# A change to a kernel

A Trainium2 kernel in Tile. Each change is traced through the code before it is run; then its result is given, and at the end why.

## The inputs

From the reference program:

~~~python
D_MODEL = 1024
BATCH = 1
SEQ = 512
DEPTH = 1
D_RNN = 512
RNN_BLOCKS = 8
RNN_BLOCK_DIM = D_RNN // RNN_BLOCKS
CONV_WIDTH = 4
LRU_C = 8.0
N_HEADS = 8
N_KV = 2
HPG = N_HEADS // N_KV
HEAD_DIM = 64
D_ATTN = N_HEADS * HEAD_DIM
D_MIX = D_RNN + D_ATTN
KV_W = N_KV * HEAD_DIM
CMP_LEN = 32
CMP_STRIDE = 16
CMP_HIDDEN = 256
SLC_BLK = 64
SLC_TOPN = 16
WIN = 512
WIN_Q_BLK = 128
SLC_Q_BLK = 64
FORCE_SCORE = 1.0e4
ROPE_THETA = 500000.0
ROPE_DIM = HEAD_DIM // 4
D_FF = -(-8 * D_MODEL // (3 * 256)) * 256
EPS = 1e-6
IN_SIZES = (D_RNN, D_RNN, D_ATTN, KV_W, KV_W, KV_W, KV_W, KV_W, KV_W, 3 * N_HEADS)
D_IN = sum(IN_SIZES)
SPLIT_POINTS = tuple(int(v) for v in np.cumsum(IN_SIZES)[:-1])
kernel_name = "hymba_rglru_nsa_hybrid"
~~~

The reference program's inputs, by name, type and shape:

~~~text
x: float32 [1, 512, 1024]
positions: int32 [1, 512]
attn_norm_w: float32 [1, 1024]
w_in: float32 [1, 1024, 2328]
conv_w: float32 [1, 4, 512]
conv_b: float32 [1, 512]
gate_a_w: float32 [1, 8, 64, 64]
gate_a_b: float32 [1, 512]
gate_x_w: float32 [1, 8, 64, 64]
gate_x_b: float32 [1, 512]
lru_lambda: float32 [1, 512]
q_norm_w: float32 [1, 64]
k_norm_w: float32 [1, 64]
cmp_pos: float32 [1, 32, 64]
cmp_k_w1: float32 [1, 2048, 256]
cmp_k_w2: float32 [1, 256, 64]
cmp_v_w1: float32 [1, 2048, 256]
cmp_v_w2: float32 [1, 256, 64]
rnn_out_norm_w: float32 [1, 512]
attn_out_norm_w: float32 [1, 512]
w_out: float32 [1, 1024, 1024]
ffn_norm_w: float32 [1, 1024]
w_gate: float32 [1, 1024, 2816]
w_up: float32 [1, 1024, 2816]
w_down: float32 [1, 2816, 1024]
~~~

## The kernel

This version passes the check below. Parts that the changes do not touch are left out, as marked.

~~~python
import math
from contextlib import ExitStack
import numpy as np
import concourse.bass as bass
import concourse.tile as tile
from concourse import mybir
from concourse._compat import with_exitstack
from concourse.masks import make_identity
F32 = mybir.dt.float32
F32R = mybir.dt.float32r
BF16 = mybir.dt.bfloat16
I32 = mybir.dt.int32
# ... lines 13 to 15 left out
PSUM = bass.MemoryType.PSUM
P = 128
T = 512
D = 1024
DF = 2816
NT = T // P
KC = D // P
HD = 64
NCMP = 31
CST = 16
CLEN = 32
HID = 256
EPS = 1e-6
NEG = -1.0e30
INV_FREQ = [float(v) for v in np.power(np.float64(500000.0), -np.arange(8) * 2.0 / 16.0).astype(np.float32)]
GELU_C0 = math.sqrt(2.0 / math.pi)
GELU_C1 = GELU_C0 * 0.044715
TWO_PI = 2.0 * math.pi
R_ANW, R_CW, R_CB, R_GA, R_GX, R_LAM, R_RW, R_AW, R_POS = 0, 8, 24, 28, 32, 36, 40, 44, 48
N_ROWS = 64
def _split(v, bits):
    m, e = math.frexp(v)
    return math.ldexp(round(m * (1 << bits)), e - bits)
@with_exitstack
def hybrid_layer(ctx, tc, x, pos, pack, w_in, gate_a, gate_x, qnw, knw, ck1, ck2, cv1, cv2, w_out, fnw, w_gate, w_up, w_down, out):
    nc = tc.nc
    V, S, G, PE = nc.vector, nc.scalar, nc.gpsimd, nc.tensor
# ... lines 43 to 63 stand in the diff
        mm(o, l[0], r[0], start, False)
        mm(o, l[0], r[1], False, False)
        mm(o, l[1], r[0], False, stop)
    def tp(o, i, n=P):
        PE.transpose(o, i, ident[:n, :n])
    def lo_of(o, full, hi):
        V.tensor_tensor(out=o, in0=full, in1=f(hi), op=ALU.subtract)
    def weights(src, a, b):
        raw = wst.tile([P, 1024], F32, tag="raw", bufs=3, name=nm("raw"))
        rv = raw[:, : a * b].rearrange("p (a b) -> p a b", a=a)
        if isinstance(src, list):
            for i, sv in enumerate(src):
                nc.sync.dma_start(out=rv[i * 64 : (i + 1) * 64], in_=sv)
        else:
            nc.sync.dma_start(out=rv, in_=src)
        hi = wst.tile([P, 1024], F32R, tag="whi", name=nm("whi"))
        lo = wst.tile([P, 1024], F32R, tag="wlo", name=nm("wlo"))
        S.copy(hi[:, : a * b], raw[:, : a * b])
        lo_of(lo[:, : a * b], raw[:, : a * b], hi[:, : a * b])
        return [tuple(t[:, : a * b].rearrange("p (a b) -> p a b", a=a)[:, i] for t in (hi, lo)) for i in range(a)]
# ... lines 84 to 91 stand in the diff
    V.tensor_copy(ident_b, ident)
    ones = cst.tile([P, P], F32, name="ones")
    V.memset(ones, 1.0)
    nhalf = cst.tile([P, 16], F32, name="nhalf")
    V.memset(nhalf, -0.5)
    mask_d = cst.tile([P, P], BF16, name="mask_d")
    G.memset(mask_d, 0.0)
    G.affine_select(out=mask_d, in_=mask_d, pattern=[[-1, P]], compare_op=ALU.is_ge, fill=NEG, base=0, channel_multiplier=1)
# ... lines 100 to 106 stand in the diff
    def col(r):
        return par[:, r : r + 1]
    def rsqrt(dst, src, n, w):
        ms = small([P, 16], "ms")[: src.shape[0], :w]
        V.tensor_scalar(ms, src, 1.0 / n, EPS, ALU.mult, ALU.add)
        G.tensor_tensor(out=dst, in0=ms, in1=nhalf[: src.shape[0], :w], op=ALU.pow)
    hTh = per.tile([P, KC, T], F32R, tag="hTh", name="hTh")
# ... lines 114 to 160 stand in the diff
    sb = cst.tile([P, 4], F32, name="sp_b")
    sc_ = cst.tile([P, 4], F32, name="sp_c")
    sd = cst.tile([P, 4], F32, name="sp_d")
    V.tensor_scalar(sb, lam, -1.0, None, ALU.mult)
    V.tensor_tensor(out=sa, in0=lam, in1=sb, op=ALU.max)
    S.activation(sa, sa, AF.Tanh, scale=1.0 / 32.0)
    V.tensor_scalar(sc_, sa, 1.0, None, ALU.add)
    V.reciprocal(sc_, sc_)
    V.tensor_scalar(sa, sa, -1.0, 1.0, ALU.mult, ALU.add)
    V.tensor_tensor(out=sa, in0=sa, in1=sc_, op=ALU.mult)
    for _ in range(4):
        V.tensor_tensor(out=sa, in0=sa, in1=sa, op=ALU.mult)
    V.tensor_scalar(sc_, sa, 2.0, None, ALU.add)
    V.reciprocal(sc_, sc_)
    V.tensor_tensor(out=sa, in0=sa, in1=sc_, op=ALU.mult)
    V.tensor_tensor(out=sc_, in0=sa, in1=sa, op=ALU.mult)
    V.tensor_scalar(sd, sc_, 1.0 / 17.0, 1.0 / 15.0, ALU.mult, ALU.add)
    for j in (13, 11, 9, 7, 5, 3, 1):
        V.tensor_tensor(out=sd, in0=sd, in1=sc_, op=ALU.mult)
        V.tensor_scalar(sd, sd, 1.0 / j, None, ALU.add)
    V.tensor_tensor(out=sd, in0=sd, in1=sa, op=ALU.mult)
    V.tensor_scalar(sb, sb, 0.0, None, ALU.max)
    V.scalar_tensor_tensor(out=sb, in0=sd, scalar=2.0, in1=sb, op0=ALU.mult, op1=ALU.add)
    V.tensor_scalar(sp2, sb, 2.0, None, ALU.mult)
    sp2n = cst.tile([P, 4], F32, name="sp2n")
    V.tensor_scalar(sp2n, sb, -4.0, None, ALU.mult)
    hb = cst.tile([P, 8], F32, name="hb")
    V.tensor_scalar(hb, par[:, R_GA : R_GA + 8], 0.5, None, ALU.mult)
    rwn = cst.tile([P, 4], F32, name="rwn")
    V.tensor_scalar(rwn, par[:, R_RW : R_RW + 4], -0.5, None, ALU.mult)
    gwr = wst.tile([P, 8, P], F32, tag="raw", bufs=3, name="gwr")
    G.memset(gwr, 0.0)
    for j, gsrc in enumerate((gate_a, gate_x)):
# ... lines 194 to 209 stand in the diff
            s = 3 - k
            V.scalar_tensor_tensor(out=c[:, s:], in0=xr[:, : T - s], scalar=col(R_CW + 4 * k + m), in1=c[:, s:], op0=ALU.mult, op1=ALU.add)
        h, l = b2("xch", F32R), b2("xcl", F32R)
# ... lines 213 to 313 stand in the diff
    nc.gpsimd.dma_start(out=kw, in_=knw.to_broadcast([P, HD]))
    V.tensor_scalar(qw, qw, 0.125, None, ALU.mult)
    def normrope(raw, wv, t0, nt, rows=P):
        nh = raw.shape[1]
        sq = b2("sq")[:rows, : nh * HD].rearrange("p (h d) -> p h d", d=HD)
        G.tensor_tensor(out=sq, in0=raw, in1=raw, op=ALU.mult)
        ss = small([P, 8], "ssh")[:rows, :nh]
        V.tensor_reduce(out=ss, in_=sq, axis=AX.X, op=ALU.add)
        rs = small([P, 8], "rsh")[:rows, :nh]
        rsqrt(rs, ss, HD, nh)
        V.tensor_tensor(out=raw, in0=raw, in1=rs.unsqueeze(2).to_broadcast([rows, nh, HD]), op=ALU.mult)
        G.tensor_tensor(out=raw, in0=raw, in1=wv[:rows].unsqueeze(1).to_broadcast([rows, nh, HD]), op=ALU.mult)
        hh = nh // nt
        xa = small([P, 8, 16], "rpa", bufs=2)[:rows, :nh]
        xb = small([P, 8, 16], "rpb", bufs=2)[:rows, :nh]
        for t in range(nt):
            r = raw[:, t * hh : (t + 1) * hh]
            ct = cos16[:rows, t0 + t].rearrange("p a b -> p (a b)").unsqueeze(1).to_broadcast([rows, hh, 16])
            st = [sin16[:rows, t0 + t, j].unsqueeze(1).to_broadcast([rows, hh, 8]) for j in range(2)]
            a_, b_ = xa[:, t * hh : (t + 1) * hh], xb[:, t * hh : (t + 1) * hh]
            V.tensor_tensor(out=a_, in0=r[:, :, 0:16], in1=ct, op=ALU.mult)
# ... lines 335 to 342 stand in the diff
                k = 2 * kk + a
                for t in range(NT):
                    mm3(acc[t][:, :n], hT(k, t * P, (t + 1) * P), ws[a], k == 0, k == KC - 1)
        return acc
    def dup(ap, nh):
        return ap.unsqueeze(2).to_broadcast([ap.shape[0], nh, 2, HD])
    def split_v(src, rt, t, br):
# ... lines 350 to 369 stand in the diff
        g = g2[t][:, 0:256].rearrange("p (j h d) -> p j h d", j=2, d=HD)
        S.activation(kraw[t // 2][:, t % 2, 2:4], g[:, 0], AF.Copy, scale=rt)
        split_v(g[:, 1], rt, t, 1)
        gt = cst.tile([P, 2, 4, 3], F32, name=f"gates{t}")
        rh = small([P, 1], "rh")
        V.tensor_scalar(rh, rt, 0.5, None, ALU.mult)
        gtf = gt.rearrange("p a b c -> p (a b c)")
# ... lines 377 to 411 stand in the diff
            G.memset(kt[:, 504:544], 0.0)
            S.copy(kt[0:64, 0:512], pt[0:64, :])
            S.copy(kt[64:128, 0:511], pt[64:128, 1:512])
            kts.append(kt)
# ... lines 416 to 441 stand in the diff
    for j in range(2):
# ... lines 443 to 449 stand in the diff
            a = b2("a").rearrange("p (l g c) -> p l g c", l=8, g=2)
            for g in range(2):
                src = cmp_in[j][g][:, 16 * u : 16 * u + 512].rearrange("p (c l s) -> p l s c", l=8, s=2) if False else None
                kt = cmp_in[j][g]
                src = kt[:, 16 * u * 0 : 512 + 0].rearrange("p (c l s) -> p l s c", c=CLEN, s=2)[:, :, 0, :] if u == 0 else \
                    kt[:, 16:528].rearrange("p (c l s) -> p l s c", c=CLEN, s=2)[:, :, 0, :]
                V.tensor_tensor(out=a[:, :, g], in0=src, in1=posT[:, 8 * u : 8 * u + 8].unsqueeze(2).to_broadcast([P, 8, CLEN]), op=ALU.add)
# ... lines 457 to 459 left out
        for kk in range(4):
            ws = weights(w1[kk * 512 : (kk + 1) * 512].rearrange("(a p) n -> p a n", p=P), 4, HID)
            for i in range(4):
                l = 4 * kk + i
                u, o = divmod(l, 8)
                st = (ah[u][:, o * 64 : (o + 1) * 64], al[u][:, o * 64 : (o + 1) * 64])
                mm3(ph[:64, :HID], st, ws[i], l == 0, l == 15)
        hz = b2("hz")[:64, :HID]
        hu = b2("hu")[:64, :HID]
        S.copy(hz, ph[:64, :HID])
        G.tensor_tensor(out=hu, in0=hz, in1=hz, op=ALU.mult)
        G.tensor_scalar(hu, hu, GELU_C1, GELU_C0, ALU.mult, ALU.add)
# ... lines 472 to 483 stand in the diff
            kr = small([64, 1, HD], "kr", bufs=1)
            S.copy(kr.rearrange("p a b -> p (a b)"), po[:64, :HD])
            normrope(kr, kw, 4, 1, rows=64)
            kd2 = small([64, 2, 2, HD], "kd2", F32R, bufs=1)
# ... lines 488 to 494 stand in the diff
        else:
            for g in range(2):
                rows = slice(g * CLEN, (g + 1) * CLEN)
# ... lines 498 to 524 stand in the diff
            for g in range(2):
                q = qT[i][g][:, h * P : (h + 1) * P]
                mm(scv[:, h, g], q, kcT[:, 0, g], False, False)
                mm(scv[:, h, g], q, kcT[:, 1, g], False, h == 3 and g == 1)
        sc8 = pc[:, :256].rearrange("p (a c) -> p a c", c=CLEN)
        mx = small([P, 8], "mx")
        V.tensor_reduce(out=mx, in_=sc8, axis=AX.X, op=ALU.max)
        V.tensor_scalar(mx, mx, -1.0e20, None, ALU.max)
        pcs = b2("pcs")[:, :256].rearrange("p (a c) -> p a c", c=CLEN)
        V.tensor_tensor(out=pcs, in0=sc8, in1=mx.unsqueeze(2).to_broadcast([P, 8, CLEN]), op=ALU.subtract)
        S.activation(pcs, pcs, AF.Exp)
        sm = small([P, 8], "sm")
        V.tensor_reduce(out=sm, in_=pcs, axis=AX.X, op=ALU.add)
        V.tensor_scalar(sm, sm, 1.0e-30, None, ALU.max)
        V.reciprocal(sm, sm)
# ... lines 540 to 546 stand in the diff
        S.copy(pch, pt[:64])
# ... lines 548 to 554 stand in the diff
                nmx = small([P, 4], "nmx")
# ... lines 556 to 562 stand in the diff
                        q = qT[i][g][:, h * P : (h + 1) * P]
                        mm(sv[:, hj], q, kh[:, :n], True, False)
                        mm(sv[:, hj], q, kl[:, :n], False, False)
                        mm(sv[:, hj, i * P : nk], ident_b, mask_d, False, True)
                    hs = slice(hb_ * per_bank, (hb_ + 1) * per_bank)
# ... lines 568 to 574 stand in the diff
                V.tensor_scalar(cf, rsum, 1.0e-30, None, ALU.max)
                V.reciprocal(cf, cf)
                V.tensor_tensor(out=cf, in0=cf, in1=gt[:, g, :, 1 + br], op=ALU.mult)
# ... lines 578 to 587 stand in the diff
                    mm3(po, vv, (ph_, pl_), False, br == 1 and j == i)
# ... lines 589 to 610 stand in the diff
            S.activation(xn[hf], x_sb[:, i, hf * 512 : (hf + 1) * 512], AF.Square, accum_out=ss2[:, hf : hf + 1])
        s1 = small([P, 1], "s1")
        V.tensor_tensor(out=s1, in0=ss2[:, 0:1], in1=ss2[:, 1:2], op=ALU.add)
        r2 = small([P, 1], "r2")
# ... lines 615 to 621 stand in the diff
            dh = h2h[:, 4 * hf : 4 * hf + 4, i * P : (i + 1) * P]
# ... lines 623 to 642 stand in the diff
                        l = tuple(w[:, mi * P : (mi + 1) * P] for w in wgt[j][k])
                        mm3(pp[:, :nn], l, (h2h[:, k, a0:a1], h2l[:, k, a0:a1]), k == 0, k == KC - 1)
                h, l = tiles[mi]
                tt = cst.tile([P, 544], F32, tag="misc", name=nm("ft"), bufs=3)[:, :nn]
                S.activation(tt, pg[:, :nn], AF.Tanh, scale=0.5)
                V.scalar_tensor_tensor(out=tt, in0=tt, scalar=1.0, in1=pg[:, :nn], op0=ALU.add, op1=ALU.mult)
                V.scalar_tensor_tensor(out=tt, in0=tt, scalar=0.5, in1=pu[:, :nn], op0=ALU.mult, op1=ALU.mult)
                S.copy(h[:, a0:a1], tt)
                lo_of(l[:, a0:a1], tt, h[:, a0:a1])
# ... lines 652 to 658 stand in the diff
        for kk in range(NK // 2):
            ws = weights(w_down[kk * 256 : (kk + 1) * 256, hf * 512 : (hf + 1) * 512].rearrange("(a p) n -> p a n", p=P), 2, 512)
            for a in range(2):
                k = 2 * kk + a
                if k < NK - TAIL:
                    for t in range(NT):
                        step(k, t, ws[a])
                else:
                    wl[k] = ws[a]
        for t in range(NT):
            for k in range(NK - TAIL, NK):
                step(k, t, wl[k])
            xs = x_sb[:, t, hf * 512 : (hf + 1) * 512]
            V.tensor_tensor(out=xs, in0=accs[t], in1=xs, op=ALU.add)
            nc.sync.dma_start(out=out[t * P : (t + 1) * P, hf * 512 : (hf + 1) * 512], in_=xs)
def kernel(**inputs):
# ... lines 675 to 682 left out
    ins = {
# ... lines 684 to 691 left out
    for name, v in ins.items():
        v = np.ascontiguousarray(v)
        arrays[f"in_{name}_dram"] = v
        args.append(nc.dram_tensor(f"in_{name}_dram", v.shape, mybir.dt.from_np(v.dtype), kind="ExternalInput").ap())
# ... lines 696 to 700 left out
~~~

## The check

Each version is built for the chip and then run in the instruction-level simulator with its race detector on. The run must end, and the outputs must be finite and agree with the reference within bounds. A version can fail by a data race, a semaphore race, a deadlock, NaN or inf, wrong values, a read of memory that it has not written, or a refusal by the build. The simulator fills memory that was never written with NaN and refuses most reads of bytes that still belong to an earlier tile. Tile gives a tile its slot at its first write; tiles of one tag take their slots in the order in which the code first writes them, while other ready work may be reordered; a deadlock over slots is found when the kernel is built. The race detector takes semaphore waits and drains, with what follows from them, as order. Queue order serves between TensorE's matmuls and transposes, except in the row-tile case below; on another engine it does not order a compute instruction's write after an earlier compute instruction's read, whatever the distance. It also counts as data races, when nothing orders them, two engines on one PSUM bank and 32-partition quadrant, reads included; two matmuls from different row tiles of one tiling mode into one bank and quadrant; and two Pool instructions in which different Q7 cores both read or both write the same 16 partitions, the cores being counted from each operand's start partition. A wait on an engine's compute instruction covers its earlier compute instructions. Most reads of SBUF or PSUM bytes last written under another tensor's name are refused, padding included.

## Change 1, to the kernel above

~~~diff
--- before.py
+++ after.py
@@ -43,21 +43,26 @@
     cst = ctx.enter_context(tc.tile_pool(name="cst", bufs=1))
     per = ctx.enter_context(tc.tile_pool(name="per", bufs=1))
     wst = ctx.enter_context(tc.tile_pool(name="wst", bufs=4))
-    big = ctx.enter_context(tc.tile_pool(name="big", bufs=44))
+    big = ctx.enter_context(tc.tile_pool(name="big", bufs=1))
     sml = ctx.enter_context(tc.tile_pool(name="sml", bufs=4))
-    psp = ctx.enter_context(tc.tile_pool(name="psp", bufs=8, space=PSUM))
+    psp = ctx.enter_context(tc.tile_pool(name="psp", bufs=2, space=PSUM))
     cnt = [0]
     def nm(s):
         cnt[0] += 1
         return f"{s}_{cnt[0]}"
-    def bank(s="ps"):
-        return psp.tile([P, 512], F32, tag="ps", name=nm(s))
-    def b2(s, dt=F32):
-        return big.tile([P, 512], dt, tag="big", name=nm(s))
+    SLOTS = {"pers": 22, "yr": 8, "tmp": 14}
+    def bank(s, tag):
+        return psp.tile([P, 512], F32, tag=tag, name=nm(s))
+    def b2(s, dt=F32, tag="tmp"):
+        return big.tile([P, 512], dt, tag=tag, name=nm(s), bufs=SLOTS[tag])
     def small(shape, s, dt=F32, bufs=None):
         return sml.tile(shape, dt, tag=s, name=nm(s), **({} if bufs is None else {"bufs": bufs}))
     def f(ap):
         return ap.bitcast(F32)
+    def after(ins, *prev):
+        for p in prev:
+            tc.add_manual_dep(ins.ins, p.ins.name, mybir.DependencyInfo(mybir.DependencyClass.NoSync, mybir.DependencyReason.DATA), reason="order")
+        return ins
     def mm(o, l, r, start, stop):
         PE.matmul(o, lhsT=l, rhs=r, start=start, stop=stop)
     def mm3(o, l, r, start, stop):
@@ -84,8 +89,12 @@
     x_sb = per.tile([P, NT, D], F32, name="x_sb")
     pk = cst.tile([P, 544], F32, tag="misc", name="pk", bufs=3)[:N_ROWS, :P]
     nc.scalar.dma_start(out=pk, in_=pack)
-    for t in range(NT):
-        (nc.sync if t % 2 == 0 else nc.scalar).dma_start(out=x_sb[:, t], in_=x[t * P : (t + 1) * P])
+    pi = cst.tile([8, P], I32, name="pi")
+    G.memset(pi, 0)
+    def load_x(t):
+        nc.sync.dma_start(out=x_sb[:, t], in_=x[t * P : (t + 1) * P])
+    load_x(0)
+    load_x(1)
     ident = cst.tile([P, P], F32, name="ident")
     make_identity(nc, ident)
     ident_b = cst.tile([P, P], BF16, name="ident_b")
@@ -100,7 +109,7 @@
     mask_x = cst.tile([P, 8, 56], BF16, name="mask_x")
     G.memset(mask_x, 0.0)
     G.affine_select(out=mask_x, in_=mask_x, pattern=[[0, 8], [-CST, 56]], compare_op=ALU.is_ge, fill=NEG, base=24 * CST - (CLEN - 1), channel_multiplier=1)
-    ptp = bank("ptp")
+    ptp = bank("ptp", "t")
     tp(ptp[:, :N_ROWS], pk, N_ROWS)
     par = cst.tile([P, N_ROWS], F32, name="par")
     V.tensor_copy(par, ptp[:, :N_ROWS])
@@ -114,47 +123,98 @@
     hTl = per.tile([P, KC, T], F32R, tag="hTl", name="hTl")
     ssx = cst.tile([P, NT], F32, name="ssx")
     rstd = cst.tile([P, NT], F32, name="rstd")
-    for t in range(NT):
-        for u in range(2):
-            pt = bank("xT")
-            for c in range(4):
-                tp(pt[:, c * P : (c + 1) * P], x_sb[:, t, (4 * u + c) * P : (4 * u + c + 1) * P])
-            for c in range(4):
-                k = 4 * u + c
-                S.activation(hTh[:, k, t * P : (t + 1) * P], pt[:, c * P : (c + 1) * P], AF.Copy, scale=col(R_ANW + k))
-                V.scalar_tensor_tensor(
-                    out=hTl[:, k, t * P : (t + 1) * P], in0=pt[:, c * P : (c + 1) * P], scalar=col(R_ANW + k),
-                    in1=f(hTh[:, k, t * P : (t + 1) * P]), op0=ALU.mult, op1=ALU.subtract)
-    for t in range(NT):
-        jk = b2("jk")
-        jk2 = b2("jk")
-        ss2 = small([P, 2], "ss2")
-        S.activation(jk, x_sb[:, t, :512], AF.Square, accum_out=ss2[:, 0:1])
-        S.activation(jk2, x_sb[:, t, 512:], AF.Square, accum_out=ss2[:, 1:2])
-        V.tensor_tensor(out=ssx[:, t : t + 1], in0=ss2[:, 0:1], in1=ss2[:, 1:2], op=ALU.add)
-    rsqrt(rstd, ssx, D, NT)
+    def x_half(hf):
+        for k in range(0, KC, 2):
+            pt = bank("xT", "st"[(k // 2) % 2])
+            for c in range(2):
+                for t in range(2):
+                    tp(pt[:, (2 * c + t) * P : (2 * c + t + 1) * P], x_sb[:, 2 * hf + t, (k + c) * P : (k + c + 1) * P])
+            for c in range(2):
+                src = pt[:, c * 256 : (c + 1) * 256]
+                hi = hTh[:, k + c, hf * 256 : (hf + 1) * 256]
+                S.activation(hi, src, AF.Copy, scale=col(R_ANW + k + c))
+                V.scalar_tensor_tensor(out=hTl[:, k + c, hf * 256 : (hf + 1) * 256], in0=src, scalar=col(R_ANW + k + c), in1=f(hi), op0=ALU.mult, op1=ALU.subtract)
+    def x_stats():
+        for t in range(NT):
+            jk = b2("jk")
+            jk2 = b2("jk")
+            ss2 = small([P, 2], "ss2")
+            S.activation(jk, x_sb[:, t, :512], AF.Square, accum_out=ss2[:, 0:1])
+            S.activation(jk2, x_sb[:, t, 512:], AF.Square, accum_out=ss2[:, 1:2])
+            V.tensor_tensor(out=ssx[:, t : t + 1], in0=ss2[:, 0:1], in1=ss2[:, 1:2], op=ALU.add)
+        rsqrt(rstd, ssx, D, NT)
     hT = lambda k, lo_, hi_: (hTh[:, k, lo_:hi_], hTl[:, k, lo_:hi_])
-    def proj_cm(c0):
-        acc = [bank("pcm") for _ in range(4)]
-        for kk in range(4):
-            ws = weights(w_in[kk * 256 : (kk + 1) * 256, c0 : c0 + 512].rearrange("(a p) n -> p a n", p=P), 2, 512)
+    def w_in_piece(kk, c0, n):
+        return weights(w_in[kk * 256 : (kk + 1) * 256, c0 : c0 + n].rearrange("(a p) n -> p a n", p=P), 2, n)
+    def proj_cm(c0, tags):
+        acc = [bank("pcm", tags[i]) for i in range(4)]
+        def step(w, k, a0, a1):
+            for m in range(4):
+                l = tuple(p[:, m * P : (m + 1) * P] for p in w)
+                mm3(acc[m][:, a0:a1], l, hT(k, a0, a1), k == 0 and a0 == 0, k == KC - 1)
+        if c0 == 0:
+            x_half(0)
+            ws = w_in_piece(0, c0, 512) + w_in_piece(1, c0, 512)
+            load_x(2)
+            load_x(3)
+            for k in range(4):
+                step(ws[k], k, 0, 256)
+            x_half(1)
+            for k in range(4):
+                step(ws[k], k, 256, 512)
+        for kk in range(2 if c0 == 0 else 0, 4):
+            ws = w_in_piece(kk, c0, 512)
             for a in range(2):
-                k = 2 * kk + a
-                for m in range(4):
-                    l = tuple(w[:, m * P : (m + 1) * P] for w in ws[a])
-                    mm3(acc[m], l, hT(k, 0, T), k == 0, k == KC - 1)
+                step(ws[a], 2 * kk + a, 0, T)
         return acc
     rbc = cst.tile([P, 544], F32, tag="misc", name="rbc", bufs=3)[:, :T]
-    xr_ps = proj_cm(0)
+    xr_ps = proj_cm(0, "aabb")
+    x_stats()
     dgs = []
     for t in range(NT):
         dg = small([P, P], "dg", bufs=2)
         V.tensor_scalar(dg, ident, rstd[:, t : t + 1], None, ALU.mult)
         dgs.append(dg)
-    prb = bank("prb")
+    prb = bank("prb", "s")
     for t in range(NT):
         mm(prb[:, t * P : (t + 1) * P], ones, dgs[t], True, True)
     S.copy(rbc, prb)
+    nc.gpsimd.dma_start(out=pi[0:4, :], in_=pos.rearrange("(t p) -> t p", p=P))
+    cpv = pos.rearrange("(c s) -> s c", s=CST)[CST - 1 : CST, 1:]
+    for g in range(2):
+        nc.gpsimd.dma_start(out=pi[4:5, g * CLEN : g * CLEN + NCMP], in_=cpv)
+    pf = cst.tile([P, 544], F32, tag="misc", name="pf", bufs=3)[:8, :P]
+    V.tensor_copy(pf, pi)
+    ppf = bank("ppf", "t")
+    tp(ppf[:, :8], pf, 8)
+    posf = cst.tile([P, 8], F32, name="posf")
+    V.tensor_copy(posf, ppf[:, :8])
+    ifr = cst.tile([P, 8], F32, name="ifr")
+    for i, v in enumerate(INV_FREQ):
+        V.memset(ifr[:, i : i + 1], v)
+    ang = cst.tile([P, 5, 8], F32, name="ang")
+    V.tensor_tensor(out=ang, in0=posf[:, 0:5].unsqueeze(2).to_broadcast([P, 5, 8]), in1=ifr.unsqueeze(1).to_broadcast([P, 5, 8]), op=ALU.mult)
+    c1 = _split(TWO_PI, 8)
+    c2 = _split(TWO_PI - c1, 11)
+    c3 = float(np.float32(TWO_PI - c1 - c2))
+    MAGIC = 12582912.0
+    cos16 = cst.tile([P, 5, 2, 8], F32, name="cos16")
+    sin16 = cst.tile([P, 5, 2, 8], F32, name="sin16")
+    for quarter, dst in ((0.25, cos16), (0.0, sin16)):
+        kq = small([P, 5, 8], "kq")
+        rd = small([P, 5, 8], "rd")
+        V.tensor_scalar(kq, ang, 1.0 / TWO_PI, quarter, ALU.mult, ALU.add)
+        V.tensor_scalar(kq, kq, MAGIC, None, ALU.add)
+        V.tensor_scalar(kq, kq, MAGIC, None, ALU.subtract)
+        V.scalar_tensor_tensor(out=rd, in0=kq, scalar=-c1, in1=ang, op0=ALU.mult, op1=ALU.add)
+        V.scalar_tensor_tensor(out=rd, in0=kq, scalar=-c2, in1=rd, op0=ALU.mult, op1=ALU.add)
+        V.scalar_tensor_tensor(out=rd, in0=kq, scalar=-c3, in1=rd, op0=ALU.mult, op1=ALU.add)
+        if quarter:
+            V.tensor_scalar(rd, rd, math.pi / 2, None, ALU.add)
+        V.tensor_scalar(rd, rd, 3.1415925, -3.1415925, ALU.min, ALU.max)
+        S.activation(dst[:, :, 0, :], rd, AF.Sin)
+    V.tensor_copy(cos16[:, :, 1, :], cos16[:, :, 0, :])
+    V.tensor_scalar(sin16[:, :, 1, :], sin16[:, :, 0, :], -1.0, None, ALU.mult)
     sp2 = cst.tile([P, 4], F32, name="sp2")
     lam = par[:, R_LAM : R_LAM + 4]
     sa = cst.tile([P, 4], F32, name="sp_a")
@@ -194,16 +254,21 @@
         gv = gsrc.rearrange("(m o) d e -> o d m e", o=2)
         for o in range(2):
             nc.gpsimd.dma_start(out=gwr[o * 64 : (o + 1) * 64, 4 * j : 4 * j + 4, o * 64 : (o + 1) * 64], in_=gv[o])
-    gwh = [b2("gwh", F32R) for _ in range(2)]
-    gwl = [b2("gwl", F32R) for _ in range(2)]
+    gwh = [b2("gwh", F32R, tag="pers") for _ in range(2)]
+    gwl = [b2("gwl", F32R, tag="pers") for _ in range(2)]
     for j in range(2):
         src = gwr[:, 4 * j : 4 * j + 4].rearrange("p a b -> p (a b)")
         S.copy(gwh[j], src)
         lo_of(gwl[j], src, gwh[j])
+    xrs = []
+    for m in range(4):
+        xr = b2("xr", tag="pers")
+        V.tensor_tensor(out=xr, in0=xr_ps[m], in1=rbc, op=ALU.mult)
+        xrs.append(xr)
+    gr_ps = proj_cm(512, "sstt")
     xc, xch, xcl = [], [], []
     for m in range(4):
-        xr = b2("xr")
-        V.tensor_tensor(out=xr, in0=xr_ps[m], in1=rbc, op=ALU.mult)
+        xr = xrs[m]
         c = b2("xc")
         V.tensor_scalar(c, xr, col(R_CW + 12 + m), col(R_CB + m), ALU.mult, ALU.add)
         for k in (2, 1, 0):
@@ -213,101 +278,63 @@
         S.copy(h, c)
         lo_of(l, c, h)
         xc.append(c), xch.append(h), xcl.append(l)
-    gr_ps = proj_cm(512)
-    ge = []
     zs = []
     for m in range(4):
-        z = b2("z")
+        z = b2("z", tag="pers")
         V.tensor_tensor(out=z, in0=gr_ps[m], in1=rbc, op=ALU.mult)
         zs.append(z)
-    vs_, bxs = [], []
+    tgs = []
     for m in range(4):
         tg = []
         for j in range(2):
-            pg = bank("pg")
+            pg = bank("pg", "st"[j])
             mm3(pg, (gwh[j][:, m * P : (m + 1) * P], gwl[j][:, m * P : (m + 1) * P]), (xch[m], xcl[m]), True, True)
-            tt = b2("tg")
+            tt = b2("tg", tag="yr")
             S.activation(tt, pg, AF.Tanh, bias=hb[:, 4 * j + m : 4 * j + m + 1], scale=0.5)
             tg.append(tt)
-        ta, ti = tg
-        v = b2("v")
-        S.activation(v, ta, AF.Tanh, bias=sp2[:, m : m + 1], scale=sp2[:, m : m + 1])
-        e = ta
-        S.activation(e, ta, AF.Exp, bias=sp2n[:, m : m + 1], scale=sp2n[:, m : m + 1])
-        V.scalar_tensor_tensor(out=ti, in0=ti, scalar=1.0, in1=xc[m], op0=ALU.add, op1=ALU.mult)
-        V.tensor_scalar(e, e, 0.5, 0.5, ALU.mult, ALU.add)
-        u = b2("u")
-        V.scalar_tensor_tensor(out=u, in0=v, scalar=1.0, in1=e, op0=ALU.add, op1=ALU.mult)
-        V.scalar_tensor_tensor(out=u, in0=u, scalar=2.0, in1=e, op0=ALU.subtract, op1=ALU.mult)
-        a = e
-        V.scalar_tensor_tensor(out=a, in0=v, scalar=1.0, in1=u, op0=ALU.subtract, op1=ALU.mult)
-        G.tensor_tensor(out=ti, in0=ti, in1=u, op=ALU.mult)
-        vs_.append(v), bxs.append((a, ti))
-        z = zs[m]
-        z2 = b2("z2")
-        G.tensor_tensor(out=z2, in0=z, in1=z, op=ALU.mult)
-        G.tensor_scalar(z2, z2, GELU_C1, GELU_C0, ALU.mult, ALU.add)
-        G.tensor_tensor(out=z2, in0=z2, in1=z, op=ALU.mult)
-        S.activation(z2, z2, AF.Tanh)
-        V.scalar_tensor_tensor(out=z, in0=z2, scalar=1.0, in1=z, op0=ALU.add, op1=ALU.mult)
-        ge.append(z)
-    for m in range(4):
-        S.activation(vs_[m], vs_[m], AF.Sqrt)
-    yrh, yrl = [], []
-    prs = bank("prs")
-    for m in range(4):
-        a, bx = bxs[m]
-        G.tensor_tensor(out=bx, in0=bx, in1=vs_[m], op=ALU.mult)
-        V.tensor_tensor_scan(out=bx, data0=a, data1=bx, initial=0.0, op0=ALU.mult, op1=ALU.add)
-        y = ge[m]
-        V.tensor_tensor(out=y, in0=y, in1=bx, op=ALU.mult)
-        G.tensor_tensor(out=a, in0=y, in1=y, op=ALU.mult)
-        h, l = b2("yrh", F32R), b2("yrl", F32R)
-        S.activation(h, y, AF.Copy, scale=rwn[:, m : m + 1])
-        V.scalar_tensor_tensor(out=l, in0=y, scalar=rwn[:, m : m + 1], in1=f(h), op0=ALU.mult, op1=ALU.subtract)
-        yrh.append(h), yrl.append(l)
-        for t in range(NT):
-            mm(prs[:, t : t + 1], a[:, t * P : (t + 1) * P], ones[:, 0:1], m == 0 and t == 0, m == 3 and t == 3)
+        tgs.append(tg)
+    def recurrence():
+        vs_, bxs, ge, tanhs = [], [], [], []
+        for m in range(4):
+            ta, ti = tgs[m]
+            v = b2("v", tag="pers")
+            S.activation(v, ta, AF.Tanh, bias=sp2[:, m : m + 1], scale=sp2[:, m : m + 1])
+            e = b2("e")
+            S.activation(e, ta, AF.Exp, bias=sp2n[:, m : m + 1], scale=sp2n[:, m : m + 1])
+            bx = b2("bx")
+            V.scalar_tensor_tensor(out=bx, in0=ti, scalar=1.0, in1=xc[m], op0=ALU.add, op1=ALU.mult)
+            V.tensor_scalar(e, e, 0.5, 0.5, ALU.mult, ALU.add)
+            u = b2("u")
+            V.scalar_tensor_tensor(out=u, in0=v, scalar=1.0, in1=e, op0=ALU.add, op1=ALU.mult)
+            V.scalar_tensor_tensor(out=u, in0=u, scalar=2.0, in1=e, op0=ALU.subtract, op1=ALU.mult)
+            V.scalar_tensor_tensor(out=e, in0=v, scalar=1.0, in1=u, op0=ALU.subtract, op1=ALU.mult)
+            G.tensor_tensor(out=bx, in0=bx, in1=u, op=ALU.mult)
+            vs_.append(v), bxs.append((e, bx))
+        for m in range(4):
+            z = zs[m]
+            z2 = b2("z2")
+            G.tensor_tensor(out=z2, in0=z, in1=z, op=ALU.mult)
+            G.tensor_scalar(z2, z2, GELU_C1, GELU_C0, ALU.mult, ALU.add)
+            G.tensor_tensor(out=z2, in0=z2, in1=z, op=ALU.mult)
+            tanhs.append(S.activation(z2, z2, AF.Tanh))
+            V.scalar_tensor_tensor(out=z, in0=z2, scalar=1.0, in1=z, op0=ALU.add, op1=ALU.mult)
+            ge.append(z)
+        for m in range(4):
+            after(S.activation(vs_[m], vs_[m], AF.Sqrt), *tanhs)
+        for m in range(4):
+            a, bx = bxs[m]
+            G.tensor_tensor(out=bx, in0=bx, in1=vs_[m], op=ALU.mult)
+            V.tensor_tensor_scan(out=bx, data0=a, data1=bx, initial=0.0, op0=ALU.mult, op1=ALU.add)
+            y = ge[m]
+            V.tensor_tensor(out=y, in0=y, in1=bx, op=ALU.mult)
+            G.tensor_tensor(out=a, in0=y, in1=y, op=ALU.mult)
+            h, l = b2("yrh", F32R, tag="yr"), b2("yrl", F32R, tag="yr")
+            S.activation(h, y, AF.Copy, scale=rwn[:, m : m + 1])
+            V.scalar_tensor_tensor(out=l, in0=y, scalar=rwn[:, m : m + 1], in1=f(h), op0=ALU.mult, op1=ALU.subtract)
+            yrh.append(h), yrl.append(l)
+            ysq.append(a)
+    yrh, yrl, ysq = [], [], []
     rsr = cst.tile([P, NT], F32, name="rsr")
-    rsqrt(rsr, prs[:, :NT], 4.0 * 512, NT)
-    pi = cst.tile([P, 544], I32, tag="misc", name="pi", bufs=3)[:8, :P]
-    G.memset(pi, 0)
-    nc.gpsimd.dma_start(out=pi[0:4, :], in_=pos.rearrange("(t p) -> t p", p=P))
-    cpv = pos.rearrange("(c s) -> s c", s=CST)[CST - 1 : CST, 1:]
-    for g in range(2):
-        nc.gpsimd.dma_start(out=pi[4:5, g * CLEN : g * CLEN + NCMP], in_=cpv)
-    pf = cst.tile([P, 544], F32, tag="misc", name="pf", bufs=3)[:8, :P]
-    V.tensor_copy(pf, pi)
-    ppf = bank("ppf")
-    tp(ppf[:, :8], pf, 8)
-    posf = cst.tile([P, 8], F32, name="posf")
-    V.tensor_copy(posf, ppf[:, :8])
-    ifr = cst.tile([P, 8], F32, name="ifr")
-    for i, v in enumerate(INV_FREQ):
-        V.memset(ifr[:, i : i + 1], v)
-    ang = cst.tile([P, 5, 8], F32, name="ang")
-    V.tensor_tensor(out=ang, in0=posf[:, 0:5].unsqueeze(2).to_broadcast([P, 5, 8]), in1=ifr.unsqueeze(1).to_broadcast([P, 5, 8]), op=ALU.mult)
-    c1 = _split(TWO_PI, 8)
-    c2 = _split(TWO_PI - c1, 11)
-    c3 = float(np.float32(TWO_PI - c1 - c2))
-    MAGIC = 12582912.0
-    cos16 = cst.tile([P, 5, 2, 8], F32, name="cos16")
-    sin16 = cst.tile([P, 5, 2, 8], F32, name="sin16")
-    for quarter, dst in ((0.25, cos16), (0.0, sin16)):
-        kq = small([P, 5, 8], "kq")
-        rd = small([P, 5, 8], "rd")
-        V.tensor_scalar(kq, ang, 1.0 / TWO_PI, quarter, ALU.mult, ALU.add)
-        V.tensor_scalar(kq, kq, MAGIC, None, ALU.add)
-        V.tensor_scalar(kq, kq, MAGIC, None, ALU.subtract)
-        V.scalar_tensor_tensor(out=rd, in0=kq, scalar=-c1, in1=ang, op0=ALU.mult, op1=ALU.add)
-        V.scalar_tensor_tensor(out=rd, in0=kq, scalar=-c2, in1=rd, op0=ALU.mult, op1=ALU.add)
-        V.scalar_tensor_tensor(out=rd, in0=kq, scalar=-c3, in1=rd, op0=ALU.mult, op1=ALU.add)
-        if quarter:
-            V.tensor_scalar(rd, rd, math.pi / 2, None, ALU.add)
-        V.tensor_scalar(rd, rd, 3.1415925, -3.1415925, ALU.min, ALU.max)
-        S.activation(dst[:, :, 0, :], rd, AF.Sin)
-    V.tensor_copy(cos16[:, :, 1, :], cos16[:, :, 0, :])
-    V.tensor_scalar(sin16[:, :, 1, :], sin16[:, :, 0, :], -1.0, None, ALU.mult)
     qw = cst.tile([P, HD], F32, name="qw")
     kw = cst.tile([P, HD], F32, name="kw")
     nc.gpsimd.dma_start(out=qw, in_=qnw.to_broadcast([P, HD]))
@@ -335,8 +362,8 @@
             V.tensor_tensor(out=b_[:, :, 8:16], in0=r[:, :, 0:8], in1=st[0], op=ALU.mult)
             V.tensor_tensor(out=b_[:, :, 0:8], in0=r[:, :, 8:16], in1=st[1], op=ALU.mult)
         V.tensor_tensor(out=raw[:, :, 0:16], in0=xa, in1=xb, op=ALU.add)
-    def proj_tm(c0, n):
-        acc = [bank("ptm") for _ in range(NT)]
+    def proj_tm(c0, n, tags):
+        acc = [bank("ptm", tags[t]) for t in range(NT)]
         for kk in range(4):
             ws = weights(w_in[kk * 256 : (kk + 1) * 256, c0 : c0 + n].rearrange("(a p) n -> p a n", p=P), 2, n)
             for a in range(2):
@@ -350,20 +377,27 @@
         h, l = vh[t // 2][:, t % 2, br], vl[t // 2][:, t % 2, br]
         S.activation(h, src, AF.Copy, scale=rt)
         V.scalar_tensor_tensor(out=l, in0=src, scalar=rt, in1=f(h), op0=ALU.mult, op1=ALU.subtract)
-    g1 = proj_tm(1536, 512)
-    kraw = [b2("kraw").rearrange("p (t h d) -> p t h d", t=2, d=HD) for _ in range(2)]
-    vh = [b2("vh", F32R).rearrange("p (t b g d) -> p t b g d", t=2, b=2, d=HD) for _ in range(2)]
-    vl = [b2("vl", F32R).rearrange("p (t b g d) -> p t b g d", t=2, b=2, d=HD) for _ in range(2)]
+    g1 = proj_tm(1536, 512, "aabb")
+    kraw = [b2("kraw", tag="pers").rearrange("p (t h d) -> p t h d", t=2, d=HD) for _ in range(2)]
+    vh = [b2("vh", F32R, tag="pers").rearrange("p (t b g d) -> p t b g d", t=2, b=2, d=HD) for _ in range(2)]
+    vl = [b2("vl", F32R, tag="pers").rearrange("p (t b g d) -> p t b g d", t=2, b=2, d=HD) for _ in range(2)]
     cvd = []
     for t in range(NT):
         rt = rstd[:, t : t + 1]
         g = g1[t].rearrange("p (j h d) -> p j h d", j=4, d=HD)
-        kcd = b2("kcd").rearrange("p (j a d) -> p j a d", j=4, d=HD)
+        kcd = b2("kcd", tag="pers").rearrange("p (j a d) -> p j a d", j=4, d=HD)
         S.activation(kcd, dup(g1[t][:, 0:256].rearrange("p (j d) -> p j d", d=HD), 4), AF.Copy, scale=rt)
         cvd.append(kcd)
         S.activation(kraw[t // 2][:, t % 2, 0:2], g[:, 2], AF.Copy, scale=rt)
         split_v(g[:, 3], rt, t, 0)
-    g2 = proj_tm(2048, 280)
+    recurrence()
+    q_ps = proj_tm(1024, 512, "sstt")
+    qraw = []
+    for t in range(NT):
+        rq = b2("qraw")
+        S.activation(rq, q_ps[t], AF.Copy, scale=rstd[:, t : t + 1])
+        qraw.append(rq)
+    g2 = proj_tm(2048, 280, "aabb")
     gates = []
     for t in range(NT):
         rt = rstd[:, t : t + 1]
@@ -377,35 +411,12 @@
         S.activation(gtf, g2[t][:, 256:280], AF.Tanh, scale=rh)
         V.tensor_scalar(gtf, gtf, 0.5, 0.5, ALU.mult, ALU.add)
         gates.append(gt)
-    kd = []
-    for u in range(2):
-        r = kraw[u].rearrange("p t h d -> p (t h) d")
-        normrope(r, kw, 2 * u, 2)
-        for t in range(2):
-            h, l = b2("kdh", F32R), b2("kdl", F32R)
-            hv = h.rearrange("p (h a d) -> p h a d", h=4, d=HD)
-            lv = l.rearrange("p (h a d) -> p h a d", h=4, d=HD)
-            src = dup(r[:, 4 * t : 4 * t + 4], 4)
-            S.copy(hv, src)
-            V.tensor_tensor(out=lv, in0=src, in1=f(hv), op=ALU.subtract)
-            kd.append((h, l))
-    kT = []
-    for h in range(4):
-        pair = []
-        for j in range(2):
-            pt = bank("kTp")
-            for t in range(NT):
-                tp(pt[:, t * P : (t + 1) * P], f(kd[t][j][:, h * P : (h + 1) * P]))
-            kt = b2("kT", F32R)
-            S.copy(kt, pt)
-            pair.append(kt)
-        kT.append(pair)
     posT = par[:, R_POS : R_POS + 16]
     cmp_in = []
     for j in range(2):
         kts = []
         for g in range(2):
-            pt = bank("cT")
+            pt = bank("cT", "t")
             for t in range(NT):
                 tp(pt[:, t * P : (t + 1) * P], cvd[t][:, 2 * j + g].rearrange("p a d -> p (a d)"))
             kt = cst.tile([P, 544], F32, tag="misc", name=nm("cmpT"), bufs=3)
@@ -416,26 +427,6 @@
         cmp_in.append(kts)
         if j == 0:
             pass
-    q_ps = proj_tm(1024, 512)
-    qT = []
-    for t in range(NT):
-        rq = b2("qraw")
-        S.activation(rq, q_ps[t], AF.Copy, scale=rstd[:, t : t + 1])
-        r = rq.rearrange("p (h d) -> p h d", d=HD)
-        normrope(r, qw, t, 1)
-        pair = []
-        for g in range(2):
-            qd = b2("qd", F32R)
-            qv = qd.rearrange("p (h a d) -> p h a d", h=4, d=HD)
-            S.copy(qv[:, :, 0], r[:, 4 * g : 4 * g + 4])
-            V.tensor_tensor(out=qv[:, :, 1], in0=r[:, 4 * g : 4 * g + 4], in1=f(qv[:, :, 0]), op=ALU.subtract)
-            pt = bank("qTp")
-            for h in range(4):
-                tp(pt[:, h * P : (h + 1) * P], f(qd[:, h * P : (h + 1) * P]))
-            qt = b2("qT", F32R)
-            S.copy(qt, pt)
-            pair.append(qt)
-        qT.append(pair)
     kcT = cst.tile([P, 2, 2, CLEN], F32R, name="kcT")
     vz = cst.tile([64, 2, 2, HD], F32R, name="vz")
     G.memset(f(vz), 0.0)
@@ -443,7 +434,7 @@
         w1, w2 = ((ck1, ck2), (cv1, cv2))[j]
         w2s = cst.tile([P, 2, HD], F32, tag="w2s", name=nm("w2s"), bufs=2)
         nc.gpsimd.dma_start(out=w2s, in_=w2.rearrange("(a p) n -> p a n", p=P))
-        ph = bank("ph")
+        ph = bank("ph", "s")
         ah = [b2("ah", F32R) for _ in range(2)]
         al = [b2("al", F32R) for _ in range(2)]
         for u in range(2):
@@ -472,12 +463,12 @@
         G.tensor_tensor(out=hu, in0=hu, in1=hz, op=ALU.mult)
         S.activation(hu, hu, AF.Tanh)
         V.scalar_tensor_tensor(out=hz, in0=hu, scalar=1.0, in1=hz, op0=ALU.add, op1=ALU.mult)
-        pt = bank("hTp")
+        pt = bank("hTp", "t")
         for a in range(2):
             tp(pt[:, a * 64 : (a + 1) * 64], hz[:, a * P : (a + 1) * P], 64)
         hTt = small([P, 2, 64], "hTt", bufs=2)
         S.activation(hTt.rearrange("p a b -> p (a b)"), pt[:, :128], AF.Copy, scale=0.5)
-        po = bank("cmo")
+        po = bank("cmo", "s")
         for a in range(2):
             mm(po[:64, :HD], hTt[:, a], w2s[:, a], a == 0, a == 1)
         if j == 0:
@@ -488,7 +479,7 @@
             src = kr.to_broadcast([64, 2, HD])
             S.copy(kd2[:, 0], src)
             V.tensor_tensor(out=kd2[:, 1], in0=src, in1=f(kd2[:, 0]), op=ALU.subtract)
-            pk2 = bank("kcTp")
+            pk2 = bank("kcTp", "t")
             for a in range(2):
                 tp(pk2[:, a * 64 : (a + 1) * 64], f(kd2[:, a].rearrange("p a d -> p (a d)")), 64)
             S.copy(kcT.rearrange("p a g c -> p (a g c)"), pk2[:, :128])
@@ -498,27 +489,65 @@
                 src = po[rows, :HD]
                 S.copy(vz[rows, 0, g], src)
                 V.tensor_tensor(out=vz[rows, 1, g], in0=src, in1=f(vz[rows, 0, g]), op=ALU.subtract)
-    for hf in range(2):
-        ws = []
-        for c in range(2):
-            ws += weights(w_out[c * 256 : (c + 1) * 256, hf * 512 : (hf + 1) * 512].rearrange("(a p) n -> p a n", p=P), 2, 512)
+    qT = []
+    for t in range(NT):
+        r = qraw[t].rearrange("p (h d) -> p h d", d=HD)
+        normrope(r, qw, t, 1)
+        pair = []
+        for g in range(2):
+            qd = b2("qd", F32R)
+            qv = qd.rearrange("p (h a d) -> p h a d", h=4, d=HD)
+            S.copy(qv[:, :, 0], r[:, 4 * g : 4 * g + 4])
+            V.tensor_tensor(out=qv[:, :, 1], in0=r[:, 4 * g : 4 * g + 4], in1=f(qv[:, :, 0]), op=ALU.subtract)
+            pt = bank("qTp", "t")
+            for h in range(4):
+                tp(pt[:, h * P : (h + 1) * P], f(qd[:, h * P : (h + 1) * P]))
+            qt = b2("qT", F32R, tag="pers")
+            S.copy(qt, pt)
+            pair.append(qt)
+        qT.append(pair)
+    kd = []
+    for u in range(2):
+        r = kraw[u].rearrange("p t h d -> p (t h) d")
+        normrope(r, kw, 2 * u, 2)
+        for t in range(2):
+            h, l = b2("kdh", F32R), b2("kdl", F32R)
+            hv = h.rearrange("p (h a d) -> p h a d", h=4, d=HD)
+            lv = l.rearrange("p (h a d) -> p h a d", h=4, d=HD)
+            src = dup(r[:, 4 * t : 4 * t + 4], 4)
+            S.copy(hv, src)
+            V.tensor_tensor(out=lv, in0=src, in1=f(hv), op=ALU.subtract)
+            kd.append((h, l))
+    kT = []
+    for h in range(4):
+        pair = []
+        for j in range(2):
+            pt = bank("kTp", "t")
+            for t in range(NT):
+                tp(pt[:, t * P : (t + 1) * P], f(kd[t][j][:, h * P : (h + 1) * P]))
+            kt = b2("kT", F32R, tag="pers")
+            S.copy(kt, pt)
+            pair.append(kt)
+        kT.append(pair)
+    prs = bank("prs", "b")
+    for m in range(4):
         for t in range(NT):
-            po = bank("por")
-            for m in range(4):
-                mm3(po, (yrh[m][:, t * P : (t + 1) * P], yrl[m][:, t * P : (t + 1) * P]), ws[m], m == 0, m == 3)
-            xs = x_sb[:, t, hf * 512 : (hf + 1) * 512]
-            V.scalar_tensor_tensor(out=xs, in0=po, scalar=rsr[:, t : t + 1], in1=xs, op0=ALU.mult, op1=ALU.add)
-    wo = [weights([w_out[512 + g * 256 + c * HD : 512 + g * 256 + (c + 1) * HD].unsqueeze(1) for g in range(2)], 1, D)[0] for c in range(4)]
+            mm(prs[:, t : t + 1], ysq[m][:, t * P : (t + 1) * P], ones[:, 0:1], m == 0 and t == 0, m == 3 and t == 3)
+    rsqrt(rsr, prs[:, :NT], 4.0 * 512, NT)
     fbc = cst.tile([P, D], F32, name="fbc")
     nc.gpsimd.dma_start(out=fbc, in_=fnw.to_broadcast([P, D]))
-    h2h = per.tile([P, KC, T], F32R, tag="hTh", name="h2h")
-    h2l = per.tile([P, KC, T], F32R, tag="hTl", name="h2l")
+    p_ar = per.tile([P, KC, T], F32, tag="hTh", name="p_ar")
+    t_ar = per.tile([P, KC, T], F32R, tag="hTl", name="t_ar")
+    turn = {"p": 0, "t": 0}
+    def arena(key):
+        turn[key] += 1
+        return (p_ar if key == "p" else t_ar)[:, turn[key] % KC]
     def attention(i):
         nk = (i + 1) * P
         n = max(256, nk)
         per_bank = 2 if n == 256 else 1
         gt = gates[i]
-        pc = bank("pc")
+        pc = bank("pc", "s")
         scv = pc[:, :256].rearrange("p (h g c) -> p h g c", h=4, g=2)
         mm(pc[:, :256].rearrange("p (a c) -> p a c", c=CLEN), ident_b, mask_x[:, :, 24 - 8 * i : 56 - 8 * i], True, False)
         for h in range(4):
@@ -540,7 +569,7 @@
         V.tensor_tensor(out=sm.rearrange("p (h g) -> p h g", g=2), in0=sm.rearrange("p (h g) -> p h g", g=2),
                         in1=gt[:, :, :, 0].rearrange("p g h -> p h g"), op=ALU.mult)
         G.tensor_tensor(out=pcs, in0=pcs, in1=sm.unsqueeze(2).to_broadcast([P, 8, CLEN]), op=ALU.mult)
-        pt = bank("pcT")
+        pt = bank("pcT", "t")
         for h in range(4):
             tp(pt[:64, h * P : (h + 1) * P], pcs[:, 2 * h : 2 * h + 2].rearrange("p a c -> p (a c)"))
         pch, pcl = b2("pch", F32R)[:64], b2("pcl", F32R)[:64]
@@ -548,7 +577,7 @@
         lo_of(pcl, pt[:64], pch)
         yT = b2("yT").rearrange("p (c q) -> p c q", q=P)
         for g in range(2):
-            po = bank("po")
+            po = bank("po", "a")
             mm3(po, tuple(vz[:, a].rearrange("p g d -> p (g d)") for a in range(2)), (pch, pcl), True, False)
             for br in range(2):
                 kh, kl = kT[2 * br + g]
@@ -556,7 +585,7 @@
                 rsum = small([P, 4], "rsum")
                 ps_ = []
                 for hb_ in range(4 // per_bank):
-                    sb_ = bank("s")
+                    sb_ = bank("s", "s")
                     sv = sb_[:, : n * per_bank].rearrange("p (h k) -> p h k", k=n)
                     for hj in range(per_bank):
                         h = hb_ * per_bank + hj
@@ -568,7 +597,7 @@
                     V.tensor_reduce(out=nmx[:, hs], in_=sv[:, :, :nk], axis=AX.X, op=ALU.max, negate=True)
                     for hj in range(per_bank):
                         h = hb_ * per_bank + hj
-                        p_ = b2("p")
+                        p_ = arena("p")
                         S.activation(p_[:, :nk], sv[:, hj, :nk], AF.Exp, bias=nmx[:, h : h + 1], accum_out=rsum[:, h : h + 1])
                         ps_.append(p_)
                 cf = small([P, 4], "cf")
@@ -578,10 +607,10 @@
                 for h in range(4):
                     G.tensor_scalar(ps_[h][:, :nk], ps_[h][:, :nk], cf[:, h : h + 1], 1.0, ALU.mult, ALU.mult)
                 for j in range(i + 1):
-                    pt = bank("pT")
+                    pt = bank("pT", "t")
                     for h in range(4):
                         tp(pt[:, h * P : (h + 1) * P], ps_[h][:, j * P : (j + 1) * P])
-                    ph_, pl_ = b2("pTh", F32R), b2("pTl", F32R)
+                    ph_, pl_ = arena("t"), arena("t")
                     S.copy(ph_, pt)
                     lo_of(pl_, pt, ph_)
                     vv = tuple(z[j // 2][:, j % 2, br].rearrange("p g d -> p (g d)") for z in (vh, vl))
@@ -589,22 +618,44 @@
             S.copy(yT[g * 64 : (g + 1) * 64], po[g * 64 : (g + 1) * 64].rearrange("p (c q) -> p c q", q=P))
         sq = b2("ysq").rearrange("p (c q) -> p c q", q=P)
         G.tensor_tensor(out=sq, in0=yT, in1=yT, op=ALU.mult)
-        pss = bank("pss")
+        pss = bank("pss", "t")
         for c in range(4):
             mm(pss[:, 0:1], sq[:, c], ones[:, 0:1], c == 0, c == 3)
         G.tensor_tensor(out=yT, in0=yT, in1=par[:, R_AW : R_AW + 4].unsqueeze(2).to_broadcast([P, 4, P]), op=ALU.mult)
-        yh, yl = b2("yh", F32R), b2("yl", F32R)
+        yh, yl = b2("yh", F32R, tag="pers"), b2("yl", F32R, tag="pers")
         yf = yT.rearrange("p c q -> p (c q)")
         S.copy(yh, yf)
         lo_of(yl, yf, yh)
         ra = small([P, 1], "ra")
         rsqrt(ra, pss[:, 0:1], 512, 1)
-        for hf in range(2):
-            pw = bank("pw")
+        return yh, yl, ra
+    ys = [attention(i) for i in range(NT)]
+    for hf in range(2):
+        ws = []
+        for c in range(2):
+            ws += weights(w_out[c * 256 : (c + 1) * 256, hf * 512 : (hf + 1) * 512].rearrange("(a p) n -> p a n", p=P), 2, 512)
+        for t in range(NT):
+            po = bank("por", "b")
+            for m in range(4):
+                mm3(po, (yrh[m][:, t * P : (t + 1) * P], yrl[m][:, t * P : (t + 1) * P]), ws[m], m == 0, m == 3)
+            xs = x_sb[:, t, hf * 512 : (hf + 1) * 512]
+            V.scalar_tensor_tensor(out=xs, in0=po, scalar=rsr[:, t : t + 1], in1=xs, op0=ALU.mult, op1=ALU.add)
+    wo = [[], []]
+    for hf in range(2):
+        for c in range(2):
+            src = [w_out[512 + g * 256 + 2 * c * HD : 512 + g * 256 + 2 * (c + 1) * HD, hf * 512 : (hf + 1) * 512].rearrange("(a p) n -> p a n", p=HD) for g in range(2)]
+            wo[hf] += weights(src, 2, 512)
+    h2h = per.tile([P, KC, T], F32R, tag="hTh", name="h2h")
+    h2l = per.tile([P, KC, T], F32R, tag="hTl", name="h2l")
+    for hf in range(2):
+        for i in range(NT):
+            yh, yl, ra = ys[i]
+            pw = bank("pw", "ab"[i % 2])
             for c in range(4):
-                mm3(pw, (yh[:, c * P : (c + 1) * P], yl[:, c * P : (c + 1) * P]), tuple(w[:, hf * 512 : (hf + 1) * 512] for w in wo[c]), c == 0, c == 3)
+                mm3(pw, (yh[:, c * P : (c + 1) * P], yl[:, c * P : (c + 1) * P]), wo[hf][c], c == 0, c == 3)
             xs = x_sb[:, i, hf * 512 : (hf + 1) * 512]
             V.scalar_tensor_tensor(out=xs, in0=pw, scalar=ra, in1=xs, op0=ALU.mult, op1=ALU.add)
+    def norm2(i):
         ss2 = small([P, 2], "ss2")
         xn = [b2("xn") for _ in range(2)]
         for hf in range(2):
@@ -615,7 +666,7 @@
         rsqrt(r2, s1, D, 1)
         for hf in range(2):
             V.scalar_tensor_tensor(out=xn[hf], in0=x_sb[:, i, hf * 512 : (hf + 1) * 512], scalar=r2, in1=fbc[:, hf * 512 : (hf + 1) * 512], op0=ALU.mult, op1=ALU.mult)
-            pt = bank("h2p")
+            pt = bank("h2p", "t")
             for c in range(4):
                 tp(pt[:, c * P : (c + 1) * P], xn[hf][:, c * P : (c + 1) * P])
             pv = pt.rearrange("p (c q) -> p c q", q=P)
@@ -623,20 +674,23 @@
             S.copy(dh, pv)
             V.tensor_tensor(out=h2l[:, 4 * hf : 4 * hf + 4, i * P : (i + 1) * P], in0=pv, in1=f(dh), op=ALU.subtract)
     for i in range(NT):
-        attention(i)
+        norm2(i)
     gh, gl = [], []
+    gtags = [t for t in ("yr", "tmp", "pers") for _ in range(SLOTS[t])]
+    def gtag():
+        return gtags.pop(0)
     SPLIT_TILES = 4
     for grp in range(DF // 256):
         wg = [weights(wsrc[kk * 512 : (kk + 1) * 512, grp * 256 : (grp + 1) * 256].rearrange("(a p) n -> p a n", p=P), 4, 256)
               for kk in range(2) for wsrc in (w_gate, w_up)]
         wgt = {0: wg[0] + wg[2], 1: wg[1] + wg[3]}
-        tiles = [(b2("gh", F32R), b2("gl", F32R)) for _ in range(2)]
+        tiles = [(b2("gh", F32R, tag=gtag()), b2("gl", F32R, tag=gtag())) for _ in range(2)]
         for h, l in tiles:
             gh.append(h), gl.append(l)
         pieces = [(0, 256), (256, 512)] if grp < SPLIT_TILES // 2 else [(0, 512)]
         for a0, a1 in pieces:
             for mi in range(2):
-                pg, pu = bank("fg"), bank("fu")
+                pg, pu = bank("fg", "s"), bank("fu", "t")
                 nn = a1 - a0
                 for j, pp in enumerate((pg, pu)):
                     for k in range(KC):
@@ -652,7 +706,7 @@
     NK = DF // P
     TAIL = 4
     for hf in range(2):
-        accs = [bank("fd") for _ in range(NT)]
+        accs = [bank("fd", ("aabb", "sstt")[hf][t]) for t in range(NT)]
         def step(k, t, w):
             mm3(accs[t], (gh[k][:, t * P : (t + 1) * P], gl[k][:, t * P : (t + 1) * P]), w, k == 0, k == NK - 1)
         wl = {}
~~~

### Trace

1. Hunks, in the diff's order.
 - Pools: `big` splits into tags pers 22, yr 8, tmp 14. `psp` becomes tags s, t, a, b with 2 banks each. `after` is new.
 - `pi` becomes its own tile, and x loads go through `load_x`, all on sync.
 - `x_half` writes hTh/hTl by halves. `x_stats` moves later. `proj_cm(0)` accumulates in column halves.
 - Position and sin/cos code moves up.
 - `xrs` is formed before `gr_ps`. The recurrence becomes a function that runs after g1.
 - q projection precedes g2. Compression precedes qT, kd and kT. prs moves later.
 - p and pT tiles become slices of `p_ar` and `t_ar`.
 - Both output projections follow attention, `wo` has a new layout, norm2 is separate, and FFN tiles take tags by `gtag`.

2. Totals: 22+8+14 = 44 slots, as before. PSUM is 4 tags × 2 = 8 banks, as before.
 - SBUF in bytes: big 90112, per 49152, wst 11×4096 = 45056, cst about 18560 (misc 6528, fbc 4096, pi's new 512), sml about 8448.
 - The sum is 211328 against about 208 KiB (the usable figure in the Trainium skill's SBUF page). It fits with about 1.5 KB left, 512 B being the growth.

3. `x_half`: do the columns agree? `tp(pt[:, (2 * c + t) * P ...` puts t=0,1 of chunk k+c in columns c*256..c*256+255. `src` takes exactly those and writes hTh[:, k+c, hf*256:...]. For k=6, hf=1, chunks 6 and 7 take x_sb tiles 2 and 3, loaded by `load_x(2)` and `load_x(3)` before `x_half(1)`. All 8 chunks are written.

4. Half accumulation: start is `k == 0 and a0 == 0`. At k=0, columns 0:256 carry start, which clears the bits of the whole 2 KiB bank (the Trainium skill, PSUM page). Does the second half then lose or inherit data?
 - Its first matmul has start False, finds clear bits at 256:512 and overwrites; the next two add.
 - No second start reaches the bank, so the first half keeps its sum. k=4..7 add over 0:512. Each acc has its own bank.

5. PSUM tags.
 - ptp takes t and the xT banks alternate s, t, while xr_ps holds a,a,b,b.
 - prb takes s, ppf t, gr_ps s,s,t,t; z drains those, then pg takes s and t. xr is read before g1 takes a,a,b,b. q_ps takes s,s,t,t, and g2 takes a,a,b,b after g1 drains.
 - Attention: pc and scores on s, pcT/pT/pss on t, po on a. For i=3, four score banks pass through two s slots, each freed by its Exp.
 - FFN: fg s, fu t; fd aabb, then sstt.

6. misc has 3 slots and four cmpT tiles. The fourth waits for the first, whose readers are the later V adds of j=0. Meanwhile its cT bank holds one of two t banks. Does that close a circle? Those adds need posT, cmpT 0 and 1, and tmp slots for `a`, `ah`, `al`; none needs t. The slot therefore frees, and hTp follows.

7. tmp (14).
 - After the conv, xc, xch and xcl hold 12; pg frees 8.
 - Recurrence at m=3 has 3 earlier e/bx pairs plus e, bx, u and xc[3]: 10.
 - Four e tiles stay as ysq. With qraw there are 8; ah and al with the current `a` bring 13.
 - hz comes after ph finishes, which frees ah/al. At kd: ysq 4, kd 8, sq 1 = 13 once qraw has gone.
 - prs reads ysq before attention's tiles. No wait points forward.

8. pers (22).
 - gw 4, xr 4, z 4, kraw/vh/vl 6, kcd 4 = 22. v takes slots freed by gw or xr, whose readers stand earlier.
 - Later: vh/vl 4, kraw 2, qT 8, kT 8 = 22, then kraw is gone once kd exists: 20. yh/yl of i=0 make at most 22.
 - Is i=1 stuck? It takes the two slots of qT[0], last read by attention(0)'s scores. i=2 and i=3 take qT[1] and qT[2]. It is enough.
 - yr: 8 tg tiles are dead after e and bx, before the first yrh.

9. Recurrence: e is no longer ta in place, but both Tanh and Exp read `ta`, and bx is `(ti+1)*xc`. The values are unchanged. y uses `ge[m]`, and ysq[m] holds y*y until prs. `after` puts each Sqrt behind the traced Tanh calls on the same engine; those write z2, not v, so NoSync carries no data hazard.

10. pos: `G.memset(pi, 0)` covers all 8 rows; the DMAs fill 0..3 and parts of row 4, and `V.tensor_copy(pf, pi)` follows. cos16 and sin16 exist before normrope. rbc is written before pf, so misc order holds.

11. Arenas: p_ar takes hTh's slot after the last projection. Writes cover `:nk`, reads are `j * P` blocks with j ≤ i, so none is unwritten. Eight p slices hold two groups of four; each t pair is read by `mm3(po` before the cycle returns. These are ordinary tile regions, so Tile adds the waits. h2h's first write comes after attention's last read.

12. `wo`: partition g*64+d, index 2c+a holds row 512+g*256+(2c+a)*64+d, which matches yh chunk 2c+a. Both sides are [64, 2, 512]. Four hi/lo pairs fill the 4 wst slots after the earlier `ws` is consumed. ra has 4 buffers for its 4 live tiles.

13. FFN: 11 groups × 2 tiles × 2 = 44 equals the length of gtags. yr is freed by por, tmp by xn's readers, pers by pw. No b2 call follows; tt uses misc.

14. Weighing: no fault follows from the printed lines. The riskiest new accesses are yh/yl in the pers tag, closed by attention(i)'s last `q = qT[i][g]...` matmuls, and the second column half, closed by `k == 0 and a0 == 0`. Lines 457 to 459 are unseen. The forecast is a pass, with slot deadlock as the main remaining doubt.

Verdict before the run: it passes the check (chance of passing: 82 in 100).

### Result

The version passed the check.

## Why change 1 passed

A near version deadlocked:

~~~text
DeadlockException: Deadlock detected!
Tile kTp_342_1781 (needed by I-1782, InstMatmult from kernel.py::73) is waiting for a slot of tag 't' of pool 'psp' (bufs=2); all of that tag's slots are held by kTp_338_1767, kTp_340_1774.
Tile kT_339_1772 (needed by I-1773, InstTensorCopy from kernel.py::529) is waiting for a slot of tag 'pers' of pool 'big' (bufs=22); all of that tag's slots are held by kT_335_1758, kT_337_1765, kdh_320_1718, kdh_322_1722, kdh_330_1745, kdh_332_1749, kdl_321_1719, kdl_323_1723, kdl_331_1746, kdl_333_1750, qT_274_1579, qT_277_1589, qT_286_1615, qT_289_1625, qT_298_1651, qT_301_1661, qT_310_1687, qT_313_1697, vh_123_857, vh_124_858, vl_125_859, vl_126_860.
[cut]
~~~

From that version to this one:

~~~diff
--- before.py
+++ after.py
@@ -512,5 +512,5 @@
         normrope(r, kw, 2 * u, 2)
         for t in range(2):
-            h, l = b2("kdh", F32R, tag="pers"), b2("kdl", F32R, tag="pers")
+            h, l = b2("kdh", F32R), b2("kdl", F32R)
             hv = h.rearrange("p (h a d) -> p h a d", h=4, d=HD)
             lv = l.rearrange("p (h a d) -> p h a d", h=4, d=HD)
~~~

The easiest place to break was `big`: its slots are now counted per tag by `SLOTS = {"pers": 22, "yr": 8, "tmp": 14}`. The line that keeps it right is `h, l = b2("kdh", F32R), b2("kdl", F32R)`, which puts the four kd pairs in `tmp`.

Every `kT` tile reads all four `kd[t][j]` of one kind. The kdh tiles are last read at h=3, j=0 and the kdl tiles at h=3, j=1, so none is free while the first `kT` tiles are written. In `pers` this leaves vh/vl 4, qT 8 and kT 8, or 20, with kraw's 2 at most 22. In `tmp`, ysq 4, kd 8 and one `sq` make 13 of 14.

The near version put kd in `pers`. The message lists 22 holders: kT 2, kdh/kdl 8, qT 8, vh/vl 4. kT_339 waits for one of them, while kdh/kdl wait for later kTp transposes. Those need a `t` bank, and kTp_338 and kTp_340 hold both. kTp_338 likely waits for its copy into kT_339. The rule comes from the message: a tile waits until a slot of its own tag is free. Spare room in another tag does not help.

On a chip. No chip run of this version is shown, and a pass in the simulator leaves that open.

The trace in hindsight. The forecast was right. Steps 7 and 8 decided it: kd is counted in `tmp` (4 + 8 + 1 = 13) and left out of `pers` (4 + 2 + 8 + 8 = 22, then 20). The recount agrees with both, with step 2's sum of 211328, and with step 13's 44 tiles. The trace did not say that kd in `pers` would fail, which the near version's run shows. The cst and sml terms of step 2 can be recounted from the printed tiles, and step 14 names lines 457 to 459 as unseen. The pass settles, for the build and the simulator, the doubts over space, the two-half accumulation, and the yh/yl slots.

To carry over. When one shared pool is split into tags with fixed slot counts, add up for each tag the tiles alive together at each phase. Include sources that every tile of a growing set still reads, such as kd while the `kT` tiles are written, and follow the PSUM banks whose evacuation waits for those slots.
